# A change to a kernel

A Trainium2 kernel in Tile for eight cores. Each change is traced through the code before it is run; then its result is given, and at the end why.

## The inputs

From the reference program:

~~~python
D_MODEL = 1024
BATCH = 1
SEQ = 512
DEPTH = 1
HEAD_DIM = 64
RWKV_HEADS = 8
RWKV_WIDTH = RWKV_HEADS * HEAD_DIM
ATT_Q_HEADS = 8
ATT_KV_HEADS = 2
ATT_GROUP = ATT_Q_HEADS // ATT_KV_HEADS
ATT_WIDTH = ATT_Q_HEADS * HEAD_DIM
KV_WIDTH = ATT_KV_HEADS * HEAD_DIM
WINDOW = 128
BLOCK = 128
DECAY_LORA = 32
ICLR_LORA = 32
GATE_LORA = 96
D_FF = 2816
N_BRANCH = 2
RMS_EPS = 1e-6
GN_EPS = 64e-5
RWKV_COLS = 3 * RWKV_WIDTH + DECAY_LORA + ICLR_LORA + GATE_LORA
ATT_COLS = ATT_WIDTH + 2 * KV_WIDTH
GATE_COLS = N_BRANCH * D_MODEL
IN_COLS = RWKV_COLS + ATT_COLS + GATE_COLS
kernel_name = "rwkv7_swa_sink_macaron_hybrid"
_first_inputs = setup_float32
_narrow_inputs = setup_float32
~~~

The reference program's inputs, by name, type and shape, before any split over the cores:

~~~text
x: bfloat16 [1, 512, 1024]
ffn1_norm: bfloat16 [1, 1024]
ffn1_w_gate: bfloat16 [1, 1024, 2816]
ffn1_w_up: bfloat16 [1, 1024, 2816]
ffn1_w_down: bfloat16 [1, 2816, 1024]
mix_norm: bfloat16 [1, 1024]
w_in: bfloat16 [1, 1024, 4512]
rwkv_mu: bfloat16 [1, 1696]
rwkv_w0: bfloat16 [1, 512]
rwkv_w_lora_up: bfloat16 [1, 32, 512]
rwkv_a0: bfloat16 [1, 512]
rwkv_a_lora_up: bfloat16 [1, 32, 512]
rwkv_g_lora_up: bfloat16 [1, 96, 512]
rwkv_k_k: bfloat16 [1, 512]
rwkv_k_a: bfloat16 [1, 512]
rwkv_r_k: bfloat16 [1, 8, 64]
rwkv_ln_w: bfloat16 [1, 512]
rwkv_ln_b: bfloat16 [1, 512]
attn_q_norm: bfloat16 [1, 64]
attn_k_norm: bfloat16 [1, 64]
attn_sinks: bfloat16 [1, 8]
w_branch_rwkv: bfloat16 [1, 512, 1024]
w_branch_attn: bfloat16 [1, 512, 1024]
w_out: bfloat16 [1, 1024, 1024]
ffn2_norm: bfloat16 [1, 1024]
ffn2_w_gate: bfloat16 [1, 1024, 2816]
ffn2_w_up: bfloat16 [1, 1024, 2816]
ffn2_w_down: bfloat16 [1, 2816, 1024]
final_norm: bfloat16 [1, 1024]
~~~

## The kernel

This version passes the check below. Parts that the changes do not touch are left out, as marked.

~~~python
import contextlib
from concourse import mybir, bass
RG = [list(range(8))]
BF = mybir.dt.bfloat16
F32 = mybir.dt.float32
U16 = mybir.dt.uint16
ACT = mybir.ActivationFunctionType
OP = mybir.AluOpType
AX = mybir.AxisListType
EXP_SET = "exp_and_others"
D, T, FF, NW = 1024, 512, 352, 800
MT = [(0, 128), (128, 128), (256, 96)]
# ... lines 13 to 25 left out
def kernel(tc, ins, outs):
    nc = tc.nc
    mm = nc.tensor.matmul
    act = nc.scalar.activation
    V, G = nc.vector, nc.gpsimd
    with tc.sbuf_pool(name="sb", bufs=1) as sb, tc.sbuf_pool(name="tmp", bufs=2) as tp, tc.psum_pool(
        name="psb", bufs=6
    ) as ppb, tc.psum_pool(name="psa", bufs=2) as ppa:
        def bank(name, dt=F32, tag="b"):
            pool = ppb if tag == "b" else ppa
            return pool.tile([128, 512] if dt == F32 else [128, 1024], dt, name=name, tag=tag)
# ... lines 37 to 49 left out
        ident = const_mask("ident", [128, 128], BF, [([[-1, 128]], OP.is_equal, 0, 1)])
        ones = sb.tile([128, 128], BF, name="ones")
# ... lines 52 to 58 left out
        mhalf = sb.tile([128, 8], F32, name="mhalf")
        V.memset(mhalf[:], -0.5)
        identf = sb.tile([128, 128], F32, name="identf")
# ... lines 62 to 67 left out
        def load_ffn(f, after=None):
            ds = []
            for nm in ("gate", "up"):
                t = sb.tile([128, 8, FF], BF, name=f"{f}{nm}", tag=f"w{nm}")
                src = ins[f"{f}_w_{nm}"][0].rearrange("(k p) f -> p k f", p=128)
# ... lines 73 to 90 left out
        xo = sb.tile([64, D], BF, name="xo")
        nc.sync.dma_start(xo[:], ins["x"][0, bass.ds(pid * 64, 64), :])
        win = sb.tile([128, 8, NW], BF, name="win")
# ... lines 94 to 97 left out
        brow = sb.tile([1, 768], BF, name="brow")
# ... lines 99 to 116 left out
        nc.sync.dma_start(win[:, :, 352:416], wsrc[:, :, bass.ds(pid * 64 + 1696, 64)])
        kvh = nc.sync.snap(pid // 4)
        nc.sync.dma_start(win[:, :, 416:480], wsrc[:, :, bass.ds(kvh * 64 + 2208, 64)])
        nc.sync.dma_start(win[:, :, 480:544], wsrc[:, :, bass.ds(kvh * 64 + 2336, 64)])
        for j in range(2):
            nc.sync.dma_start(
                win[:, :, 544 + j * 128 : 672 + j * 128], wsrc[:, :, bass.ds(pid * 128 + 2464 + j * 1024, 128)]
            )
        frow = sb.tile([1, D], BF, name="frow")
        nc.sync.dma_start(frow[:], ins["final_norm"][0:1, :])
# ... lines 127 to 131 left out
        G.tensor_tensor(dsh[:], dsh[:], ident[:], OP.subtract)
        amask = sb.tile([128, 256], F32, name="amask")
        G.memset(amask[:], 0.0)
        G.affine_select(out=amask[:], in_=amask[:], pattern=[[1, 256]], compare_op=OP.is_gt, fill=-1e30, base=0, channel_multiplier=-1)
        G.affine_select(out=amask[:], in_=amask[:], pattern=[[-1, 256]], compare_op=OP.is_ge, fill=-1e30, base=128, channel_multiplier=1)
        sel = sb.tile([128, 4, 64], BF, name="sel")
        G.memset(sel[:], 0.0)
        pw_out = {}
        for n in ("LakT", "AT0", "A0", "MrbT", "MrkT"):
            pw_out[n] = sb.tile([128, 4, 128], BF, name=n)
            G.memset(pw_out[n][:], 0.0)
        def bc(ap, n=4):
            return ap.unsqueeze(1).to_broadcast([ap.shape[0], n, ap.shape[1]])
        E_ = mybir.EngineType
# ... lines 146 to 151 stand in the diff
                n_ = src.shape[-1]
                mm(wu[:, 0:n_], lhsT=ident[:], rhs=src, start=True, stop=True, skip_group_check=True)
        wu0 = bank("wu0", tag="a")
        for _ in range(8):
            mm(wu0[:], lhsT=ones[:], rhs=onew[:], start=True, stop=True, skip_group_check=True)
        cols = sb.tile([128, 32], F32, name="cols")
        rt_ps = bank("rt_ps", BF, "a")
        nc.tensor.transpose(rt_ps[:, 0:8], rows[0:8, :], ident[0:8, 0:8])
        V.tensor_copy(cols[:, 0:8], rt_ps[:, 0:8])
# ... lines 161 to 163 left out
        for i in range(4):
            junk = tp.tile([128, D], BF, name="junk", tag="j2")
            act(junk[:], xt[i][:], ACT.Square, accum_out=ss1[:, i : i + 1])
            for k in range(8):
                nc.tensor.transpose(
                    xps[k // 2][:, (k % 2) * 512 + i * 128 : (k % 2) * 512 + i * 128 + 128],
                    xt[i][:, k * 128 : k * 128 + 128],
                    ident[:],
                )
# ... lines 173 to 186 stand in the diff
            for i in range(4):
                V.tensor_scalar(dg1[:, i, :], identf[:], rs1[:, i : i + 1], None, OP.mult)
# ... lines 189 to 202 stand in the diff
                    if nm == "gate":
                        tg = sb.tile([128, T], F32, name="tg", tag=f"ft{mi}")
                        V.tensor_tensor(tg[0:mn, :], p[0:mn, :], rb[0:mn, :], OP.mult)
                        act(tg[0:mn, :], tg[0:mn, :], ACT.Silu)
                        V.scalar_tensor_tensor(tg[0:mn, :], tg[0:mn, :], 0.5, rb[0:mn, :], OP.mult, OP.mult)
# ... lines 208 to 295 stand in the diff
                hb[:].rearrange("p t k -> p k t"), pv,
                cols[:, gcol + half * 4 : gcol + half * 4 + 4].unsqueeze(2).to_broadcast([128, 4, 64]), OP.mult,
# ... lines 298 to 316 stand in the diff
            dg = sb.tile([64, 64], F32, name="dg")
            V.tensor_scalar(dg[:], identf[0:64, 0:64], rs[:], None, OP.mult)
            pr_ = bank("prb2", tag="a")
            mm(pr_[:, 0:64], lhsT=onef[0:64, :], rhs=dg[:], start=True, stop=True)
# ... lines 321 to 343 stand in the diff
            return ev1[k // 4][:, i * 128 : i * 128 + 128, k % 4]
        def hall(k):
            return ev1[k // 4][:, :, k % 4]
        def t4(name, dt=BF):
            return sb.tile([128, 4, 64], dt, name=name)
        def b4(ap):
            return ap.unsqueeze(2).to_broadcast([128, 4, 64])
        def flat(t):
            return t[:].rearrange("p a b -> p (a b)")
# ... lines 353 to 364 stand in the diff
        gths = [sb.tile([128, T], F32, name=f"gth{j}", tag=f"ft{j}") for j in range(2)]
        def gate_act(j):
            act(gths[j][:], gths[j][:], ACT.Tanh, scale=0.5)
# ... lines 368 to 385 stand in the diff
        V.memset(lt[64:65, :], 1.0)
        V.memset(shp1[:, 0:1], 0.0)
        V.tensor_tensor(shp1[:, 1 : T + 1], pl1[0:64, :], rbf[0:64, :], OP.mult)
        rt = sb.tile([128, 4], F32, name="rt")
# ... lines 390 to 405 stand in the diff
        for i in range(4):
            mm(pza[:, i * 128 : i * 128 + 128], lhsT=lt[:, i * 128 : i * 128 + 128], rhs=wza[:], start=(i == 0), stop=(i == 3))
        pgt = [bank("pgt0", tag="a"), None]
        gate_mm(pgt[0], 0, range(4))
        pds = []
        for j in range(2):
            pd_ = bank("pds")
            pds.append(pd_)
            mm(pd_[:, 0:384], lhsT=dsh[:], rhs=pm_[:, 2 * j : 2 * j + 2, :].rearrange("p a b -> p (a b)"), start=True, stop=False)
            if j == 0:
                mm(pd_[:, 192:384], lhsT=esh[:], rhs=pm_[:, 0, :], start=False, stop=True)
            else:
# ... lines 418 to 423 stand in the diff
        aa = t4("aa", F32)
        V.tensor_scalar(aa[:], th[:, :, 64:128], 1.0, 0.5, OP.add, OP.mult)
        lwf = flat(lw)
        pc1 = bank("pc1")
# ... lines 428 to 431 left out
        mm(pc2[0:64, 256:512], lhsT=ones[:, 0:64], rhs=lwf, start=True, stop=True)
# ... lines 433 to 435 left out
        for j in range(2):
            V.tensor_tensor(
                rkv[:, 2 * j : 2 * j + 2, :], rkv[:, 2 * j : 2 * j + 2, :], pds[j][:, 0:384].rearrange("p (a b) -> p a b", a=2), OP.add
            )
        r_, k_, v_ = rkv[:, :, 0:64], rkv[:, :, 64:128], rkv[:, :, 128:192]
        kkr = t4("kkr", F32)
        V.tensor_tensor(kkr[:], k_, bc(KK), OP.mult)
        E2 = sb.tile([128, 2, 4, 64], BF, name="E2")
        act(E2[:].rearrange("p c a b -> p (c a b)"), pc1[:], ACT.Exp)
        kq = t4("kq", F32)
        act(kq[:], kkr[:], ACT.Square)
        En = t4("En")
        act(flat(En), pc1[:, 256:512], ACT.Exp, scale=-1.0)
        Er = t4("Er")
        act(flat(Er), pc2[:, 0:256], ACT.Exp)
# ... lines 451 to 504 left out
        def pair_mask(p, mask, name):
            o = pw_out[name]
            V.copy_predicated(o[:], bc(mask[:].bitcast(U16)), p[:].rearrange("p (a b) -> p a b", a=4))
# ... lines 508 to 513 left out
        act(gths[1][:], pgt[1][:], ACT.Copy)
        gate_act(0)
        G.tensor_tensor(gths[1][:], gths[1][:], rbf, OP.mult)
# ... lines 517 to 522 left out
        shp2 = sb.tile([96, T + 1], F32, name="shp2")
        sho2 = sb.tile([96, T], F32, name="sho2", tag="x2")
        G.memset(shp2[:, 0:1], 0.0)
        act(shp2[:, 1 : T + 1], pl2[0:96, :], ACT.Copy)
        G.tensor_tensor(shp2[:, 1 : T + 1], shp2[:, 1 : T + 1], rbf[0:96, :], OP.mult)
        pqk = [None, None]
        def qk_mm(j, part=None):
            if not part:
                pqk[j] = bank(f"pqk{j}", tag="a")
            for ii in range(2) if part is None else (part,):
                for k in range(8):
                    mm(
# ... lines 535 to 541 stand in the diff
                i = 2 * j + ii
                act(vb[:, i, :], pqk[j][:, ii * 192 + 128 : ii * 192 + 192], ACT.Copy, scale=rt[:, i : i + 1])
        def qk_red(j):
            V.tensor_reduce(qf[:, 2 * j : 2 * j + 2, :], qsq[j][:].rearrange("p a (c b) -> p a c b", c=2), AX.X, OP.add)
        rt2 = rt[:].unsqueeze(2).to_broadcast([128, 4, 2])
        def qk_norm():
            V.tensor_tensor(qf[:], qf[:], rt2, OP.mult)
            V.tensor_tensor(qf[:], qf[:], rt2, OP.mult)
            V.tensor_scalar(qf[:], qf[:], 1.0 / 64, 1e-6, OP.mult, OP.add)
            G.tensor_tensor(qf[:].rearrange("p a c -> p (a c)"), qf[:].rearrange("p a c -> p (a c)"), mhalf[:, 0:8], OP.pow)
            G.tensor_tensor(qf[:], qf[:], rt2, OP.mult)
        def qk_scale(j):
            for ii in range(2):
                for c in range(2):
                    i = 2 * j + ii
                    V.scalar_tensor_tensor(
                        qb[:, i, c, :], pqk[j][:, ii * 192 + c * 64 : ii * 192 + c * 64 + 64], qf[:, i, c : c + 1],
                        bcv[:, 384 + c * 64 : 448 + c * 64], OP.mult, OP.mult,
                    )
        qkT = sb.tile([64, 2, T], BF, name="qkT", tag="x3")
        def qk_transpose(c):
            pqt = bank("pqt", BF, "a")
# ... lines 564 to 570 stand in the diff
            pscs[j] = psc
            for ii in range(2):
                i = 2 * j + ii
                if i == 0:
                    mm(psc[:, 128:256], lhsT=qkT[:, 0, 0:128], rhs=qkT[:, 1, 0:128], start=True, stop=True)
                else:
                    mm(
                        psc[:, ii * 256 : ii * 256 + 256], lhsT=qkT[:, 0, i * 128 : i * 128 + 128],
                        rhs=qkT[:, 1, i * 128 - 128 : i * 128 + 128], start=True, stop=True,
                    )
# ... lines 581 to 604 stand in the diff
            V.reciprocal(den[:], den[:])
            for i in range(4):
                V.tensor_scalar(pr[:, i, :], pr[:, i, :], den[:, i : i + 1], None, OP.mult)
        prT = sb.tile([128, 4, 2, 128], BF, name="prT", tag="recv1")
        yA = sb.tile([128, 8, 64], BF, name="yA")
        def attend():
            ppt = bank("ppt", BF, "a")
            for i in range(4):
                for c in range(2):
                    if i or c:
                        nc.tensor.transpose(
                            ppt[:, i * 256 + c * 128 : i * 256 + c * 128 + 128], pr[:, i, c * 128 : c * 128 + 128], ident[:]
                        )
            act(prT[:].rearrange("p a c b -> p (a c b)")[:, 128:1024], ppt[:, 128:1024], ACT.Copy)
            po = bank("po", tag="a")
            first = True
            for i in range(4):
                for c in range(2):
                    if i == 0 and c == 0:
                        continue
                    mm(
                        po[64:128, i * 128 : i * 128 + 128], lhsT=vb[:, i - 1 + c, :], rhs=prT[:, i, c, :],
                        start=first, stop=(i == 3 and c == 1),
                    )
                    first = False
            act(yA[64:128].rearrange("p a b -> p (a b)"), po[64:128, :], ACT.Copy)
# ... lines 631 to 633 left out
        a2a(0, gall[:].rearrange("p r j t -> p r (j t)"), gsrc[:].rearrange("p s j t -> p s (j t)"))
        X = sb.tile([128, 4, 128], BF, name="X")
        st = []
        for s in range(2):
            px = bank(f"px{s}")
            pxv = px[:, 0:256].rearrange("p (a b) -> p a b", a=2)
            mm(pxv[:, :, 0:64], lhsT=ident[:], rhs=TR1[:, 2 * s : 2 * s + 2, 0:64], start=True, stop=True, skip_group_check=True)
            for ii in range(2):
                i = 2 * s + ii
                mm(pxv[:, ii, 64:128], lhsT=LakT[:, i, :], rhs=vc[:, i, :], start=False, stop=True, skip_group_check=True)
            st.append([px, pxv, AT[:, 2 * s : 2 * s + 2, :], A[:, 2 * s : 2 * s + 2, :]])
        def cp(eng, o, i):
            if eng == "a":
                act(o, i, ACT.Copy)
            else:
                V.tensor_copy(o, i)
        yR = sb.tile([64, 8, 64], BF, name="yR")
        sgb = sb.tile([96, T], BF, name="sgb")
        Bh, Kh = t4("Bh"), t4("Kh")
        dP = sb.tile([64, 2, 64], F32, name="dP")
        gt, gl, rkk, qv = t4("gt", F32), t4("gl", F32), t4("rkk", F32), t4("qv", F32)
# ... lines 655 to 682 stand in the diff
                act(sho2[:], shp2[:, 0:T], ACT.Copy, scale=cols[0:96, 25:26])
                G.tensor_tensor(Kh[:], k2[:], Er[:], OP.mult)
                G.tensor_tensor(Bh[:], bbr[:], Er[:], OP.mult)
                G.tensor_tensor(Bh[:], Bh[:], b4(kin[:]), OP.mult)
            elif lev == 1:
                qk_mm(1, 1)
                V.scalar_tensor_tensor(sho2[:], shp2[:, 1 : T + 1], icol[0:96, 1:2], sho2[:], OP.mult, OP.add)
                G.tensor_tensor(rkk[:], r_, k2[:], OP.mult)
                G.tensor_tensor(rkk[:], rkk[:], bc(RK), OP.mult)
            elif lev == 2:
                qk_sq(1)
                act(sho2[:], sho2[:], ACT.Tanh, scale=0.5)
                qk_red(1)
                qk_norm()
                V.tensor_reduce(bon[:], rkk[:], AX.X, OP.add)
                G.tensor_scalar(sgb[:], sho2[:], 1.0, 0.5, OP.add, OP.mult)
            elif lev == 3:
                G.tensor_tensor(dP[:], Pc[:], bc(ident[0:64, 0:64], 2), OP.mult)
                G.tensor_tensor(qv[:], v_, b4(bon[:]), OP.mult)
                G.tensor_tensor(qv[:], qv[:], bc(bcl[:, 64:128]), OP.add)
            elif lev == 4:
# ... lines 704 to 707 left out
                act(flat(gt), pg_[:, 0:256], ACT.Copy)
                G.tensor_tensor(gl[:], gt[:], bc(bcl[:, 0:64]), OP.mult)
                G.tensor_tensor(qv[:], qv[:], gt[:], OP.mult)
            elif lev == 5:
# ... lines 712 to 732 left out
        S = sb.tile([64, 3, 64], F32, name="S")
# ... lines 734 to 749 left out
        for i in range(4):
            y = pY[:, i * 64 : i * 64 + 64]
            mm(y, lhsT=MrkT[:, i, :], rhs=vc[:, i, :], start=(i == 0), stop=True, skip_group_check=True)
            mm(y, lhsT=MrbT[:, i, :], rhs=Z(i), start=False, stop=True, skip_group_check=True)
        state(2)
        scores(0)
        for i in range(1, 4):
            mm(
                pY[:, i * 64 : i * 64 + 64], lhsT=QT[:, i, :], rhs=Sb[:, i - 1, :],
                start=False, stop=True, skip_group_check=True,
# ... lines 760 to 764 left out
        act(ysq[:], pYv, ACT.Square)
        yss = sb.tile([128, 4], F32, name="yss")
        V.tensor_reduce(yss[:], ysq[:], AX.X, OP.add)
        V.tensor_scalar(yss[:], yss[:], 1.0 / 64, 64e-5, OP.mult, OP.add)
        yrs = sb.tile([128, 4], F32, name="yrs")
        G.tensor_tensor(yrs[:], yss[:], mhalf[:, 0:4], OP.pow)
# ... lines 771 to 774 left out
        yo = t4("yo")
        V.tensor_tensor(yo[:], yg[:], qv[:], OP.add)
        row_max()
        pyt = bank("pyt", BF)
        for i in range(4):
            nc.tensor.transpose(pyt[0:64, i * 128 : i * 128 + 128], yo[:, i, :], ident[:])
# ... lines 781 to 791 stand in the diff
        wo = sb.tile([128, 8, D], BF, name="wo")
        late(nc.sync.dma_start(wo[:], ins["w_out"][0].rearrange("(k p) d -> p k d", p=128)), gate_inst)
        load_ffn("ffn2", gate_inst)
# ... lines 795 to 801 stand in the diff
            for dt in dts:
                for r in range(8):
                    mm(
                        p[:, (dt - d0) * 64 : (dt - d0) * 64 + 64], lhsT=wb[wsl, r, dt * 128 : dt * 128 + 128], rhs=yt[wsl, r, :],
                        start=(dt == d0 and r == 0), stop=True, skip_group_check=True,
                    )
        def gated(p, j, half, name, c0=None):
            c0 = half * 256 if c0 is None else c0
            m = sb.tile([128, 4, 64], BF, name=f"{name}{half}")
            V.tensor_tensor(
                m[:], p[:, c0 : c0 + 256].rearrange("p (k t) -> p k t", k=4),
                gall[:, half * 4 : half * 4 + 4, j, :], OP.mult,
            )
            return m
        def proj_out(ms, ks, dts):
            for k in ks:
                for dt in dts:
                    mm(
                        ps2[dt // 4][:, dt % 4 * 64 : dt % 4 * 64 + 64], lhsT=wo[:, k, dt * 128 : dt * 128 + 128], rhs=ms[k // 4][:, k % 4, :],
                        start=False, stop=True, skip_group_check=True,
                    )
        branch(pR, slice(0, 64), yRll, range(8))
        mR = [gated(pR, 0, h, "mR") for h in range(2)]
        proj_out(mR, range(8), range(8))
        mA = []
        for h in range(2):
            branch(pA[h], slice(64, 128), yAll, range(4 * h, 4 * h + 4), 4 * h)
            mA.append(gated(pA[h], 1, h, "mA", 0))
# ... lines 830 to 876 stand in the diff
~~~

## The check

Each version is built for the chip and then run in the instruction-level simulator with its race detector on. The run must end, and the outputs must be finite and agree with the reference within bounds. A version can fail by a data race, a semaphore race, a deadlock, NaN or inf, wrong values, a read of memory that it has not written, or a refusal by the build. The simulator fills memory that was never written with NaN and refuses most reads of bytes that still belong to an earlier tile. Tile gives a tile its slot at its first write; tiles of one tag take their slots in the order in which the code first writes them, while other ready work may be reordered; a deadlock over slots is found when the kernel is built.

## Change 1, to the kernel above

~~~diff
--- before.py
+++ after.py
@@ -146,6 +146,12 @@
         order = tc.manual_schedule(engines={E_.PE, E_.Activation, E_.DVE, E_.Pool})
         order.__enter__()
         selb = sb.tile([128, 16], F32, name="selb")
+        V.tensor_reduce(selb[:], ident[:].rearrange("p (r q) -> p q r", r=8), AX.X, OP.add)
+        for i in range(4):
+            V.tensor_copy(sel[:, i, i * 16 : i * 16 + 16], selb[:])
+        pairm = sb.tile([128, 2, 64], F32, name="pairm")
+        for h in range(2):
+            V.tensor_tensor(pairm[:, h, :], identf[:, 0:64], identf[:, 64:128], OP.add)
         def warm(src, n):
             wu = bank("wu", tag="a")
             for _ in range(n):
@@ -173,14 +179,14 @@
         rs1 = sb.tile([128, 4], F32, name="rs1")
         V.tensor_scalar(ss1[:], ss1[:], 1.0 / D, 1e-6, OP.mult, OP.add)
         G.tensor_tensor(rs1[:], ss1[:], mhalf[:, 0:4], OP.pow)
-        xn = sb.tile([128, 8, T], BF, name="xn", tag="xn")
+        xn = [sb.tile([128, 4, T], BF, name=f"xn{h}", tag=f"xe{h}") for h in range(2)]
         for k in range(8):
             src = xps[k // 2][:, (k % 2) * 512 : (k % 2) * 512 + 512]
             if k % 2 == 1:
-                act(xn[:, k, :], src, ACT.Copy, scale=cols[:, k : k + 1])
+                act(xn[k // 4][:, k % 4, :], src, ACT.Copy, scale=cols[:, k : k + 1])
             else:
-                V.tensor_scalar(xn[:, k, :], src, cols[:, k : k + 1], None, OP.mult)
-        rb1 = sb.tile([128, T], F32, name="rb1", tag="rb")
+                V.tensor_scalar(xn[k // 4][:, k % 4, :], src, cols[:, k : k + 1], None, OP.mult)
+        rb1 = sb.tile([128, T], F32, name="rb1")
         def make_rb1():
             dg1 = sb.tile([128, 4, 128], F32, name="dg1", tag="f2a")
             prb = bank("prb", tag="a")
@@ -189,14 +195,25 @@
                 mm(prb[:, i * 128 : i * 128 + 128], lhsT=onef[:], rhs=dg1[:, i, :], start=(i == 0), stop=(i == 3))
             act(rb1[:], prb[:], ACT.Copy)
         hs_last = [None]
-        def ffn(f, rhs, rb, recv, first=None, tok=False):
+        def ffn(f, rhs, rb, recv, cc, first=None, khalf=False):
             ps_, hs, sgs = {}, [], []
+            for mi in range(3):
+                ps_["gate", mi] = bank(f"pgate{mi}")
+            for ks in (range(4), range(4, 8)) if khalf else ():
+                for mi, (m0, mn) in enumerate(MT):
+                    for k in ks:
+                        mm(
+                            ps_["gate", mi][0:mn, :], lhsT=w[f + "gate"][:, k, m0 : m0 + mn], rhs=rhs(k),
+                            start=(k == 0), stop=(k == 7),
+                        )
             for nm in ("gate", "up"):
                 for mi, (m0, mn) in enumerate(MT):
-                    p = bank(f"p{nm}{mi}")
-                    ps_[nm, mi] = p
-                    for k in range(8):
-                        mm(p[0:mn, :], lhsT=w[f + nm][:, k, m0 : m0 + mn], rhs=rhs(k), start=(k == 0), stop=(k == 7))
+                    if nm == "up":
+                        ps_[nm, mi] = bank(f"p{nm}{mi}")
+                    p = ps_[nm, mi]
+                    if nm == "up" or not khalf:
+                        for k in range(8):
+                            mm(p[0:mn, :], lhsT=w[f + nm][:, k, m0 : m0 + mn], rhs=rhs(k), start=(k == 0), stop=(k == 7))
                     if first is not None:
                         first()
                         first = None
@@ -208,88 +225,62 @@
                         sgs.append(tg)
                     else:
                         h = sb.tile([128, T], BF, name=f"ffh{mi}")
-                        if tok:
-                            V.tensor_tensor(
-                                h[0:mn, :].rearrange("p (i s q) -> p s i q", i=4, s=8),
-                                sgs[mi][0:mn, :].rearrange("p (s i q) -> p s i q", i=4, s=8),
-                                p[0:mn, :].rearrange("p (s i q) -> p s i q", i=4, s=8), OP.mult,
-                            )
-                        else:
-                            V.tensor_tensor(h[0:mn, :], sgs[mi][0:mn, :], p[0:mn, :], OP.mult)
+                        V.tensor_tensor(
+                            h[0:mn, :].rearrange("p (i s q) -> p s i q", i=4, s=8),
+                            sgs[mi][0:mn, :].rearrange("p (s i q) -> p s i q", i=4, s=8),
+                            p[0:mn, :].rearrange("p (s i q) -> p s i q", i=4, s=8), OP.mult,
+                        )
                         hs.append(h)
                         hs_last[0] = hs[0]
-            with tc.collective(replica_groups=RG, shared_outs=[recv[0][:], recv[1][:]], sems=2) as cc:
-                for half in range(2):
-                    part = sb.tile([128, 8, 4, 64], BF, name=f"part{half}")
-                    for q in range(4):
-                        dt = half * 4 + q
-                        pd = bank("pd", tag="ab"[dt % 2])
+            for q in range(4):
+                part = sb.tile([128, 4, 256], BF, name=f"part{q}")
+                for a in range(2):
+                    pd = bank("pd", tag="ab"[a])
+                    for ii in range(2):
+                        i = 2 * a + ii
                         for mi, (m0, mn) in enumerate(MT):
-                            if tok:
-                                lhsT = hs[mi][0:mn, q * 128 : q * 128 + 128]
-                                rhs_ = w[f + "down"][0:mn, mi, half * 512 : half * 512 + 512]
-                            else:
-                                lhsT = w[f + "down"][0:mn, mi, dt * 128 : dt * 128 + 128]
-                                rhs_ = hs[mi][0:mn, :]
-                            mm(pd[:], lhsT=lhsT, rhs=rhs_, start=(mi == 0), stop=(mi == 2))
-                        if tok:
-                            dst, srcv = part[:].rearrange("p s q t -> p (s q t)")[:, q * 512 : q * 512 + 512], pd[:]
-                        else:
-                            dst, srcv = part[:, :, q, :], pd[:].rearrange("p (s t) -> p s t", s=8)
-                        if q % 2 == 0:
-                            act(dst, srcv, ACT.Copy)
-                        else:
-                            V.tensor_copy(dst, srcv)
-                    if tok:
-                        inc = cc.remote_dma_broadcast_einops(
-                            recv[half][:].rearrange("p i d -> p (i d)"), part[:].rearrange("p s q t -> p (s q t)"),
-                            remote_sem=cc.sems[half], rearrange="R (S q) F -> S (R q) F",
-                        )
+                            mm(
+                                pd[:, ii * 256 : ii * 256 + 256], lhsT=hs[mi][0:mn, i * 128 : i * 128 + 128],
+                                rhs=w[f + "down"][0:mn, mi, q * 256 : q * 256 + 256], start=(mi == 0), stop=(mi == 2),
+                            )
+                    dst = part[:, 2 * a : 2 * a + 2, :].rearrange("p i d -> p (i d)")
+                    if a == 0:
+                        V.tensor_copy(dst, pd[:])
                     else:
-                        inc = cc.remote_dma_broadcast_einops(
-                            recv[half][:].rearrange("p r q t -> p r (q t)"), part[:].rearrange("p s q t -> p s (q t)"),
-                            remote_sem=cc.sems[half], rearrange="R P S F -> S P R F",
-                        )
-                    cc.wait_inc(cc.sems[half], inc, acquire=[recv[half][:]])
-        recv = [sb.tile([128, 8, 4, 64], BF, name=f"recv{h}", tag=f"recv{h}") for h in range(2)]
-        ffn("ffn1", lambda k: xn[:, k, :], rb1, recv, make_rb1)
+                        act(dst, pd[:], ACT.Copy)
+                inc = cc.remote_dma_broadcast_einops(
+                    recv[q][:].rearrange("p i d -> p (i d)"), part[:].rearrange("p i d -> p (i d)"),
+                    remote_sem=cc.sems[q], rearrange="R (S q) F -> S (R q) F",
+                )
+                cc.wait_inc(cc.sems[q], inc, acquire=[recv[q][:]])
+        def new_recv(n):
+            return [sb.tile([128, 4, 256], BF, name=f"recv{n}{q}", tag=f"recv{q}") for q in range(4)]
+        def new_every(n):
+            return (
+                [sb.tile([128, T, 4], BF, name=f"ev{n}{h}", tag=f"ev{h}" if n == 1 else f"xe{h}") for h in range(2)],
+                sb.tile([128, 8, 64], F32, name=f"rbn{n}"),
+            )
+        recv = new_recv(1)
+        ev1, rbm = new_every(1)
+        c1s = contextlib.ExitStack()
+        c1 = c1s.enter_context(
+            tc.collective(replica_groups=RG, shared_outs=[t[:] for t in (*recv, *ev1, rbm)], sems=7)
+        )
+        ffn("ffn1", lambda k: xn[k // 4][:, k % 4, :], rb1, recv, c1, make_rb1)
         rt_ps2 = bank("rt_ps2", BF, "a")
         nc.tensor.transpose(rt_ps2[:, 0:32], rows[:], ident[0:32, 0:32])
         V.tensor_copy(cols[:, 8:32], rt_ps2[:, 8:32])
         icol = sb.tile([128, 2], F32, name="icol")
         V.tensor_scalar(icol[:], cols[:, 24:26], -1.0, 1.0, OP.mult, OP.add)
         nc.scalar.preload_act_table_set(EXP_SET)
-        V.tensor_reduce(selb[:], ident[:].rearrange("p (r q) -> p q r", r=8), AX.X, OP.add)
-        for i in range(4):
-            V.tensor_copy(sel[:, i, i * 16 : i * 16 + 16], selb[:])
-        pb1 = bank("pb1", tag="b")
-        mm(pb1[:], lhsT=ones[0:1, :], rhs=brow[:, 0:512], start=True, stop=True)
-        bcv = sb.tile([128, 512], BF, name="bcv")
-        act(bcv[:], pb1[:], ACT.Copy)
-        pb2 = bank("pb2", tag="b")
-        mm(pb2[:, 0:129], lhsT=ones[0:1, :], rhs=brow[:, 512:641], start=True, stop=True)
-        bcl = sb.tile([128, 129], F32, name="bcl")
-        act(bcl[:], pb2[:, 0:129], ACT.Copy)
-        MU, KK, KA, RK, QN, KN = (bcv[:, a:b] for a, b in ((0, 192), (192, 256), (256, 320), (320, 384), (384, 448), (448, 512)))
-        fnb = sb.tile([64, D], BF, name="fnb")
-        for hh in range(2):
-            pb3 = bank("pb3", tag="b")
-            mm(pb3[0:64, :], lhsT=ones[0:1, 0:64], rhs=frow[:, hh * 512 : hh * 512 + 512], start=True, stop=True)
-            act(fnb[:, hh * 512 : hh * 512 + 512], pb3[0:64, :], ACT.Copy)
         ps1 = [bank(f"ps1{h}") for h in range(2)]
         for k in range(8):
             mm(
                 ps1[k // 4][:, k % 4 * 64 : k % 4 * 64 + 64], lhsT=xo[:, k * 128 : k * 128 + 128], rhs=ident[0:64, 0:64],
                 start=(k % 4 == 0), stop=True, skip_group_check=True,
             )
-        warm(hs_last[0][:], 6)
-        def new_every(n):
-            return (
-                [sb.tile([128, T, 4], BF, name=f"ev{n}{h}", tag=f"ev{h}") for h in range(2)],
-                sb.tile([128, 8, 64], F32, name=f"rb{n}", tag="rb"),
-            )
         hb_last = [None]
-        def send_half(cc, ps, half, gcol, ev, sq):
+        def send_half(cc, s0, ps, half, gcol, ev, sq):
             pv = ps[half][:, 0:256].rearrange("p (k t) -> p k t", k=4)
             hb = sb.tile([128, 64, 4], BF, name=f"hb{half}")
             V.tensor_tensor(
@@ -298,19 +289,17 @@
             )
             inc = cc.remote_dma_broadcast_einops(
                 ev[half][:].rearrange("p (r t) k -> p r (t k)", r=8), hb[:].rearrange("p t k -> p (t k)"),
-                remote_sem=cc.sems[half], repeat="R p f -> S p R f",
-            )
-            cc.wait_inc(cc.sems[half], inc, acquire=[ev[half][:]])
+                remote_sem=cc.sems[s0 + half], repeat="R p f -> S p R f",
+            )
+            cc.wait_inc(cc.sems[s0 + half], inc, acquire=[ev[half][:]])
             hb_last[0] = hb
             act(sq[:, half * 4 : half * 4 + 4, :], pv, ACT.Square)
-        def send_rstd(cc, sq, rb, nwarm=0, extra=None):
+        def send_rstd(cc, s0, sq, rb, nwarm=0):
             pm = bank("pm", tag="a")
             for k in range(8):
                 mm(pm[0:64, 0:1], lhsT=sq[:, k, :], rhs=dcol[:], start=(k == 0), stop=(k == 7))
             if nwarm:
                 warm(hb_last[0][:].rearrange("p t k -> p (t k)"), nwarm)
-            if extra is not None:
-                extra()
             rs = sb.tile([64, 1], F32, name="rs")
             V.tensor_scalar(rs[:], pm[0:64, 0:1], 1e-6, None, OP.add)
             G.tensor_tensor(rs[:], rs[:], mhalf[0:64, 0:1], OP.pow)
@@ -321,23 +310,43 @@
             rl = sb.tile([128, 64], F32, name="rl")
             V.tensor_copy(rl[:], pr_[:, 0:64])
             inc = cc.remote_dma_broadcast_einops(
-                rb[:], rl[:], remote_sem=cc.sems[2], repeat="R p f -> S p R f"
-            )
-            cc.wait_inc(cc.sems[2], inc, acquire=[rb[:]])
-        ev1, rbm = new_every(1)
+                rb[:], rl[:], remote_sem=cc.sems[s0 + 2], repeat="R p f -> S p R f"
+            )
+            cc.wait_inc(cc.sems[s0 + 2], inc, acquire=[rb[:]])
         x1f = sb.tile([128, 512], F32, name="x1f")
         sq1 = sb.tile([128, 8, 64], BF, name="sq", tag="sq")
-        with tc.collective(replica_groups=RG, shared_outs=[ev1[0][:], ev1[1][:], rbm[:]], sems=3) as cc:
-            for half in range(2):
-                for r in range(8):
-                    mm(
-                        ps1[half][:, 0:256], lhsT=ident[:],
-                        rhs=recv[half][:, r, :, :].rearrange("p q t -> p (q t)"),
-                        start=False, stop=True, skip_group_check=True,
-                    )
-                send_half(cc, ps1, half, 8, ev1, sq1)
-            send_rstd(cc, sq1, rbm, 7)
-        warm(hb_last[0][:].rearrange("p t k -> p (t k)"), 10)
+        def sum_shard(q):
+            for e in range(2):
+                o = ps1[q // 2][:, (2 * q + e) % 4 * 64 : (2 * q + e) % 4 * 64 + 64]
+                for i in range(4):
+                    mm(o, lhsT=recv[q][:, i, e * 128 : e * 128 + 128], rhs=sel[:, i, :], start=False, stop=True, skip_group_check=True)
+        sum_shard(0)
+        sum_shard(1)
+        send_half(c1, 4, ps1, 0, 8, ev1, sq1)
+        pb1 = bank("pb1", tag="b")
+        mm(pb1[:], lhsT=ones[0:1, :], rhs=brow[:, 0:512], start=True, stop=True)
+        bcv = sb.tile([128, 512], BF, name="bcv")
+        act(bcv[:], pb1[:], ACT.Copy)
+        pb2 = bank("pb2", tag="b")
+        mm(pb2[:, 0:129], lhsT=ones[0:1, :], rhs=brow[:, 512:641], start=True, stop=True)
+        bcl = sb.tile([128, 129], F32, name="bcl")
+        act(bcl[:], pb2[:, 0:129], ACT.Copy)
+        MU, KK, KA, RK, QN, KN = (bcv[:, a:b] for a, b in ((0, 192), (192, 256), (256, 320), (320, 384), (384, 448), (448, 512)))
+        fnb = sb.tile([128, 512], BF, name="fnb")
+        pb3 = bank("pb3", tag="b")
+        for hh in range(2):
+            mm(
+                pb3[hh * 64 : hh * 64 + 64, :], lhsT=ones[0:1, 0:64], rhs=frow[:, hh * 512 : hh * 512 + 512],
+                start=True, stop=True,
+            )
+        act(fnb[:], pb3[:], ACT.Copy)
+        warm(bcv[:], 3)
+        sum_shard(2)
+        sum_shard(3)
+        send_half(c1, 4, ps1, 1, 8, ev1, sq1)
+        send_rstd(c1, 4, sq1, rbm, 7)
+        c1s.close()
+        warm(hb_last[0][:].rearrange("p t k -> p (t k)"), 8)
         for h in range(2):
             act(x1f[:, h * 256 : h * 256 + 256], ps1[h][:, 0:256], ACT.Copy)
         def htok(k, i):
@@ -353,12 +362,13 @@
         def gate_mm(p, j, ks):
             for k in ks:
                 mm(p[:], lhsT=win[:, k, 544 + j * 128 : 672 + j * 128], rhs=hall(k), start=(k == 0), stop=(k == 7))
-        gsrc = sb.tile([128, 8, 2, 64], BF, name="gsrc")
+        gsrc = sb.tile([128, 8, 2, 64], BF, name="gsrc", tag="frow")
         gall = sb.tile([128, 8, 2, 64], BF, name="gall")
         yAll = sb.tile([128, 8, 64], BF, name="yAll")
         yRll = sb.tile([64, 8, 64], BF, name="yRll")
+        ev2, rb2 = new_every(2)
         ycc = contextlib.ExitStack()
-        cy = ycc.enter_context(tc.collective(replica_groups=RG, shared_outs=[gall[:], yAll[64:128], yRll[:]], sems=3))
+        cy = ycc.enter_context(tc.collective(replica_groups=RG, shared_outs=[gall[:], yAll[64:128], yRll[:], ev2[0][:], ev2[1][:], rb2[:]], sems=6))
         def a2a(n, dst, src):
             inc = cy.remote_dma_broadcast_einops(dst, src, remote_sem=cy.sems[n], rearrange="R P S F -> S P R F")
             cy.wait_inc(cy.sems[n], inc, acquire=[dst])
@@ -368,18 +378,25 @@
             G.tensor_scalar(gsrc[:, :, j, :], gths[j][:].rearrange("p (s t) -> p s t", s=8), 1.0, 0.5, OP.add, OP.mult)
         rbf = rbm[:].rearrange("p r t -> p (r t)")
         pl1 = bank("pl1")
-        for k in range(8):
-            mm(pl1[0:64, :], lhsT=win[:, k, 192:256], rhs=hall(k), start=(k == 0), stop=(k == 7))
+        prk = [bank(f"prk{j}") for j in range(2)]
+        def pl1_mm(ks):
+            for k in ks:
+                mm(pl1[0:64, :], lhsT=win[:, k, 192:256], rhs=hall(k), start=(k == 0), stop=(k == 7))
+        def prk_mm(j, ks):
+            for ii in range(2):
+                for k in ks:
+                    mm(
+                        prk[j][:, ii * 192 : ii * 192 + 192], lhsT=htok(k, 2 * j + ii), rhs=win[:, k, 0:192],
+                        start=(k == 0 and ii == 0), stop=True, skip_group_check=True,
+                    )
+        pl1_mm(range(4))
+        prk_mm(0, range(4))
+        pl1_mm(range(4, 8))
+        prk_mm(0, range(4, 8))
         prt = bank("prt", tag="a")
         for i in range(4):
             mm(prt[:, i : i + 1], lhsT=rbf[0:1, i * 128 : i * 128 + 128], rhs=onef[0:1, 0:1], start=(i == 0), stop=(i == 3))
-        prk = [bank(f"prk{j}") for j in range(2)]
-        for i in range(4):
-            for k in range(8):
-                mm(
-                    prk[i // 2][:, (i % 2) * 192 : (i % 2) * 192 + 192], lhsT=htok(k, i), rhs=win[:, k, 0:192],
-                    start=(k == 0), stop=(k == 7),
-                )
+        prk_mm(1, range(8))
         shp1 = sb.tile([64, T + 1], F32, name="shp1")
         sho1 = sb.tile([64, T], F32, name="sho1", tag="x0")
         lt = sb.tile([65, T], BF, name="lt")
@@ -390,16 +407,14 @@
         gate_inst = V.tensor_copy(rt[:], prt[:, 0:4])
         act(sho1[:], shp1[:, 0:T], ACT.Copy, scale=cols[0:64, 24:25])
         V.scalar_tensor_tensor(sho1[:], shp1[:, 1 : T + 1], icol[0:64, 0:1], sho1[:], OP.mult, OP.add)
-        pm_ = sb.tile([128, 4, 192], BF, name="pmu")
-        rkv = sb.tile([128, 4, 192], F32, name="rkv", tag="recv0")
+        pm_ = sb.tile([128, 4, 192], BF, name="pmu", tag="brow")
+        rkv = sb.tile([128, 4, 192], F32, name="rkv")
         def prk_src(i):
             return prk[i // 2][:, (i % 2) * 192 : (i % 2) * 192 + 192]
         for i in (0, 1):
             act(rkv[:, i, :], prk_src(i), ACT.Copy, scale=rt[:, i : i + 1])
         act(lt[0:32, :], sho1[0:32, :], ACT.Tanh)
         V.tensor_copy(lt[32:64, :], sho1[32:64, :])
-        for i in (2, 3):
-            act(rkv[:, i, :], prk_src(i), ACT.Copy, scale=rt[:, i : i + 1])
         for i in range(4):
             V.scalar_tensor_tensor(pm_[:, i, :], prk_src(i), rt[:, i : i + 1], MU, OP.mult, OP.mult)
         pza = bank("pza")
@@ -418,6 +433,8 @@
                 mm(pd_[:, 0:384], lhsT=esh[:], rhs=pm_[:, 1:3, :].rearrange("p a b -> p (a b)"), start=False, stop=True)
         th = sb.tile([128, 4, 128], F32, name="th", tag="f2a")
         act(flat(th), pza[:], ACT.Tanh, scale=0.5)
+        for i in (2, 3):
+            act(rkv[:, i, :], prk_src(i), ACT.Copy, scale=rt[:, i : i + 1])
         lw = sb.tile([128, 4, 64], BF, name="lw")
         CW = -0.5 * 0.6065306597126334
         V.tensor_scalar(lw[:], th[:, :, 0:64], 1.0, CW, OP.add, OP.mult)
@@ -535,7 +552,7 @@
                         pqk[j][:, ii * 192 : ii * 192 + 192], lhsT=htok(k, 2 * j + ii), rhs=win[:, k, 352:544],
                         start=(k == 0), stop=(k == 7),
                     )
-        qsq = [sb.tile([128, 2, 128], F32, name=f"qsq{j}") for j in range(2)]
+        qsq = [sb.tile([128, 2, 128], F32, name=f"qsq{j}", tag=f"part{2 + j}") for j in range(2)]
         def qk_sq(j):
             act(qsq[j][:], pqk[j][:, 0:384].rearrange("p (a b) -> p a b", a=2)[:, :, 0:128], ACT.Square)
             for ii in range(2):
@@ -564,7 +581,7 @@
             for i in range(4):
                 nc.tensor.transpose(pqt[0:64, i * 128 : i * 128 + 128], qb[:, i, c, :], ident[:])
             act(qkT[:, c, :], pqt[0:64, 0:512], ACT.Copy)
-        sc = sb.tile([128, 4, 256], F32, name="sc", tag="part0")
+        sc = [sb.tile([128, 2, 256], F32, name=f"sc{j}", tag=f"part{j}") for j in range(2)]
         pscs = [None, None]
         def scores(j):
             psc = bank("psc", tag="a")
@@ -581,24 +598,25 @@
         def masked(j):
             psc = pscs[j]
             if j == 0:
-                G.memset(sc[:, 0, 0:128], -1e30)
-                V.tensor_tensor(sc[:, 0, 128:256], psc[:, 128:256], amask[:, 128:256], OP.add)
-                V.tensor_tensor(sc[:, 1, :], psc[:, 256:512], amask[:], OP.add)
+                G.memset(sc[0][:, 0, 0:128], -1e30)
+                V.tensor_tensor(sc[0][:, 0, 128:256], psc[:, 128:256], amask[:, 128:256], OP.add)
+                V.tensor_tensor(sc[0][:, 1, :], psc[:, 256:512], amask[:], OP.add)
             else:
-                V.tensor_tensor(sc[:, 2:4, :], psc[:].rearrange("p (a b) -> p a b", a=2), bc(amask[:], 2), OP.add)
+                V.tensor_tensor(sc[1][:], psc[:].rearrange("p (a b) -> p a b", a=2), bc(amask[:], 2), OP.add)
         mx = sb.tile([128, 4], F32, name="mx")
         snk8 = sb.tile([128, 1], F32, name="snk8")
         nmx = sb.tile([128, 4], F32, name="nmx")
-        pr = sb.tile([128, 4, 256], BF, name="pr")
+        pr = sb.tile([128, 4, 256], BF, name="pr", tag="xo")
         den = sb.tile([128, 4], F32, name="den")
         esk = sb.tile([128, 4], F32, name="esk")
         def row_max():
-            V.tensor_reduce(mx[:], sc[:], AX.X, OP.max)
+            for j in range(2):
+                V.tensor_reduce(mx[:, 2 * j : 2 * j + 2], sc[j][:], AX.X, OP.max)
             V.tensor_scalar(snk8[:], bcl[:, 128:129], 8.0, None, OP.mult)
             V.tensor_scalar(nmx[:], mx[:], snk8[:], -0.125, OP.max, OP.mult)
         def exps(js):
             for i in js:
-                act(pr[:, i, :], sc[:, i, :], ACT.Exp, bias=nmx[:, i : i + 1], scale=0.125, accum_out=den[:, i : i + 1])
+                act(pr[:, i, :], sc[i // 2][:, i % 2, :], ACT.Exp, bias=nmx[:, i : i + 1], scale=0.125, accum_out=den[:, i : i + 1])
         def probs():
             act(esk[:], nmx[:], ACT.Exp, bias=bcl[:, 128:129])
             V.tensor_tensor(den[:], den[:], esk[:], OP.add)
@@ -655,28 +673,34 @@
         bon = sb.tile([128, 4], F32, name="bon")
         pws = {}
         for lev in range(7):
+            cur, xbs, nx = [(t_[1], t_[2], t_[3]) for t_ in st], [], []
             for s in range(2):
-                px, pxv, ATs, As = st[s]
-                xb = tp.tile([128, 2, 128], BF, name="xb", tag=f"xb{s}")
-                nat = na = nxt = None
+                _, ATs, As = cur[s]
+                nat = na = None
                 if lev < 6:
                     nat = bank("nat")
                     for ii in range(2):
                         mm(nat[:, ii * 128 : ii * 128 + 128], lhsT=As[:, ii, :], rhs=ATs[:, ii, :], start=True, stop=True)
-                    if lev < 5:
-                        na = bank("na")
-                        for ii in range(2):
-                            mm(na[:, ii * 128 : ii * 128 + 128], lhsT=ATs[:, ii, :], rhs=As[:, ii, :], start=True, stop=True)
+                if lev < 5:
+                    na = bank("na")
+                    for ii in range(2):
+                        mm(na[:, ii * 128 : ii * 128 + 128], lhsT=ATs[:, ii, :], rhs=As[:, ii, :], start=True, stop=True)
+                nx.append((nat, na))
+            for s in range(2):
+                xb = tp.tile([128, 2, 128], BF, name="xb", tag=f"xb{s}")
+                xbs.append(xb)
+                cp("av"[s], flat(xb), st[s][0][:, 0:256])
+                if lev < 6:
                     nxt = tp.tile([128, 4, 128], BF, name="nxt", tag=f"nxt{s}")
                     st[s][2], st[s][3] = nxt[:, 0:2, :], nxt[:, 2:4, :]
-                cp("a" if s == 0 else "v", flat(xb), px[:, 0:256])
-                if nat is not None:
                     nf = flat(nxt)
-                    cp("v" if s == 0 else "a", nf[:, 0:256], nat[:, 0:256])
-                    if na is not None:
-                        cp("a" if s == 0 else "v", nf[:, 256:512], na[:, 0:256])
+                    cp("va"[s], nf[:, 0:256], nx[s][0][:, 0:256])
+                    if lev < 5:
+                        cp("av"[s], nf[:, 256:512], nx[s][1][:, 0:256])
+            for s in range(2):
+                pxv, ATs, _ = cur[s]
                 for ii in range(2):
-                    mm(pxv[:, ii, :], lhsT=ATs[:, ii, :], rhs=xb[:, ii, :], start=False, stop=True, skip_group_check=True)
+                    mm(pxv[:, ii, :], lhsT=ATs[:, ii, :], rhs=xbs[s][:, ii, :], start=False, stop=True, skip_group_check=True)
             if lev == 0:
                 qk_mm(1, 0)
                 qk_red(0)
@@ -781,11 +805,10 @@
         act(yR[:].rearrange("p a b -> p (a b)"), pyt[0:64, 0:512], ACT.Copy)
         a2a(2, yRll[:], yR[:])
         exps(range(4))
-        warm(yo[:].rearrange("p a b -> p (a b)"), 14)
+        warm(yo[:].rearrange("p a b -> p (a b)"), 10)
         probs()
         attend()
         a2a(1, yAll[64:128], yA[64:128])
-        ycc.close()
         wb = sb.tile([128, 8, D], BF, name="wb")
         late(nc.sync.dma_start(wb[64:128, :, :], ins["w_branch_attn"][0].rearrange("(r p) d -> p r d", p=64)), gate_inst)
         late(nc.sync.dma_start(wb[0:64, :, :], ins["w_branch_rwkv"][0].rearrange("(r p) d -> p r d", p=64)), gate_inst)
@@ -795,7 +818,6 @@
         pA = [bank(f"pA{h}", tag="a") for h in range(2)]
         pR = bank("pR")
         ps2 = [bank(f"ps2{h}") for h in range(2)]
-        ev2, rb2 = new_every(2)
         for h in range(2):
             mm(ps2[h][:, 0:256], lhsT=identf[:], rhs=x1f[:, h * 256 : h * 256 + 256], start=True, stop=True, skip_group_check=True)
         def branch(p, wsl, yt, dts, d0=0):
@@ -830,47 +852,49 @@
         proj_out(mA, range(4), range(8))
         x2f = sb.tile([128, 512], F32, name="x2f", tag="x1f")
         sq2 = sb.tile([128, 8, 64], BF, name="sq2", tag="sq")
-        with tc.collective(replica_groups=RG, shared_outs=[ev2[0][:], ev2[1][:], rb2[:]], sems=3) as cc:
-            for half in range(2):
-                proj_out(mA, range(4, 8), range(4 * half, 4 * half + 4))
-                send_half(cc, ps2, half, 16, ev2, sq2)
+        for half in range(2):
+            proj_out(mA, range(4, 8), range(4 * half, 4 * half + 4))
+            send_half(cy, 3, ps2, half, 16, ev2, sq2)
+        for h in range(2):
+            act(x2f[:, h * 256 : h * 256 + 256], ps2[h][:, 0:256], ACT.Copy)
+        send_rstd(cy, 3, sq2, rb2, 4)
+        ycc.close()
+        recv2 = new_recv(2)
+        oall = [sb.tile([128, 8, 256], BF, name=f"oall{h}", tag=f"ev{h}") for h in range(2)]
+        c2s = contextlib.ExitStack()
+        c2 = c2s.enter_context(tc.collective(replica_groups=RG, shared_outs=[t[:] for t in (*recv2, *oall)], sems=6))
+        ffn("ffn2", lambda k: ev2[k // 4][:, :, k % 4], rb2[:].rearrange("p r t -> p (r t)"), recv2, c2, khalf=True)
+        x3 = bank("x3")
+        for dt in range(8):
+            hp = dt // 4 * 64
+            mm(
+                x3[hp : hp + 64, dt % 4 * 128 : dt % 4 * 128 + 128], lhsT=x2f[:, dt * 64 : dt * 64 + 64], rhs=identf[:],
+                start=(dt % 4 == 0), stop=True, skip_group_check=True,
+            )
+        for q in range(4):
+            hp = q // 2 * 64
+            for i in range(4):
+                mm(
+                    x3[hp : hp + 64, q % 2 * 256 : q % 2 * 256 + 256], lhsT=sel[:, i, :], rhs=recv2[q][:, i, :],
+                    start=False, stop=True, skip_group_check=True,
+                )
+        fss = sb.tile([128, 1], F32, name="fss")
+        fj = tp.tile([128, 512], F32, name="fj", tag="j2")
+        act(fj[:], x3[:], ACT.Square, accum_out=fss[:])
+        pf = bank("pf", tag="a")
+        mm(pf[:, 0:1], lhsT=pairm[:].rearrange("p a b -> p (a b)"), rhs=fss[:], start=True, stop=True)
+        fr = sb.tile([128, 1], F32, name="fr")
+        V.tensor_scalar(fr[:], pf[:, 0:1], 1.0 / D, 1e-6, OP.mult, OP.add)
+        G.tensor_tensor(fr[:], fr[:], mhalf[:, 0:1], OP.pow)
+        ob = sb.tile([128, 512], BF, name="ob")
+        odst = outs[0][0].rearrange("(r p) (h c x) -> h c p r x", p=64, h=2, c=2)
+        for c in range(2):
+            cs = slice(c * 256, c * 256 + 256)
+            V.scalar_tensor_tensor(ob[:, cs], x3[:, cs], fr[:], fnb[:, cs], OP.mult, OP.mult)
+            inc = c2.remote_dma_broadcast_einops(oall[c][:], ob[:, cs], remote_sem=c2.sems[4 + c], repeat="R p f -> S p R f")
+            c2.wait_inc(c2.sems[4 + c], inc, acquire=[oall[c][:]])
+        c2s.close()
+        for c in range(2):
             for h in range(2):
-                act(x2f[:, h * 256 : h * 256 + 256], ps2[h][:, 0:256], ACT.Copy)
-            send_rstd(cc, sq2, rb2)
-        x3 = [bank(f"x3{h}") for h in range(2)]
-        for dt in range(8):
-            mm(
-                x3[dt // 4][0:64, dt % 4 * 128 : dt % 4 * 128 + 128], lhsT=x2f[:, dt * 64 : dt * 64 + 64], rhs=identf[:],
-                start=(dt % 4 == 0), stop=True, skip_group_check=True,
-            )
-        recv2 = [sb.tile([128, 4, 512], BF, name=f"recv2{h}", tag=f"recv{h}") for h in range(2)]
-        ffn("ffn2", lambda k: ev2[k // 4][:, :, k % 4], rb2[:].rearrange("p r t -> p (r t)"), recv2, tok=True)
-        oall = [sb.tile([64, 8, 512], BF, name=f"oall{h}", tag="wb" if h == 0 else "xn") for h in range(2)]
-        odst = outs[0][0].rearrange("(r p) d -> p r d", p=64)
-        with tc.collective(replica_groups=RG, shared_outs=[oall[0][:], oall[1][:]], sems=2) as cc:
-            for half in range(2):
-                for i in range(4):
-                    mm(x3[half][0:64, :], lhsT=sel[:, i, :], rhs=recv2[half][:, i, :], start=False, stop=True, skip_group_check=True)
-            fss = sb.tile([64, 2], F32, name="fss")
-            for half in range(2):
-                fj = tp.tile([64, 512], F32, name="fj", tag="j2")
-                act(fj[:], x3[half][0:64, :], ACT.Square, accum_out=fss[:, half : half + 1])
-            fs = sb.tile([64, 1], F32, name="fs")
-            V.tensor_tensor(fs[:], fss[:, 0:1], fss[:, 1:2], OP.add)
-            V.tensor_scalar(fs[:], fs[:], 1.0 / D, 1e-6, OP.mult, OP.add)
-            fr = sb.tile([64, 1], F32, name="fr")
-            G.tensor_tensor(fr[:], fs[:], mhalf[0:64, 0:1], OP.pow)
-            ob = sb.tile([64, D], BF, name="ob")
-            for half in range(2):
-                V.scalar_tensor_tensor(
-                    ob[:, half * 512 : half * 512 + 512], x3[half][0:64, :], fr[:], fnb[:, half * 512 : half * 512 + 512],
-                    OP.mult, OP.mult,
-                )
-            for h in range(2):
-                inc = cc.remote_dma_broadcast_einops(
-                    oall[h][:], ob[:, h * 512 : h * 512 + 512], remote_sem=cc.sems[h], repeat="R p f -> S p R f"
-                )
-                cc.wait_inc(cc.sems[h], inc, acquire=[oall[h][:]])
-        for h in range(2):
-            nc.sync.dma_start(odst[:, :, h * 512 : h * 512 + 512], oall[h][:])
+                (nc.sync if h else nc.scalar).dma_start(odst[h, c], oall[c][h * 64 : h * 64 + 64])
         order.__exit__(None, None, None)
~~~

### Trace

1. Hunks in order.
- `selb`/`sel` building moves ahead of ffn1; new `pairm` [128,2,64] F32.
- `xn` becomes two [128,4,T] tiles under `xe0`/`xe1`; `rb1` loses tag `rb`.
- `ffn` takes a collective `cc` and `khalf`; gate banks are named up front; always token-major; four quarter `part{q}`/`recv{q}`.
- One collective `c1` (7 semaphores) holds recv, ev1 and rbm; `send_half`/`send_rstd` take an offset `s0`; `sum_shard` replaces the identity sum; `fnb` becomes [128,512].
- `gsrc` goes under `frow`; `cy` has 6 semaphores and also holds ev2, rb2; `prk` is split in k-halves.
- `pm_` goes under `brow`; `rkv` gets its own slot; rows 2, 3 of its copy move after `th`.
- `qsq` goes under `part2/3`, `sc` is split under `part0/1`, `pr` goes under `xo`.
- The seven-level loop does both `s` together.
- `ycc.close()` moves after ev2; ffn2 and the tail use `c2` (6 semaphores), `x3` on 128 partitions, `oall` under `ev{h}`.

2. Are `sel` and `pairm` defined from written data? `G.memset(sel[:], 0.0)` stands before the hunk. selb[p,q] sums ident[p, r*16+q], so it is 1 where p%16==q; the four copies place it in columns 0-15, 16-31, 32-48 exclusive, 48-63. `pairm` needs `identf`; its writer is in lines 62 to 67, left out, but `make_rb1` reads it too. Both inputs of the add start at partition 0, so the quadrant hang that the Trainium skill describes under "VectorE: DVE Perf Modes" cannot arise.

3. Token order in `ffn`. `h` stores token s*64+i*16+q at column i*128+s*16+q. For i=0 the lhsT columns 0-127 put s*16+q on output partitions. `R (S q) F -> S (R q) F` sends partitions S*16..S*16+15 to core S, landing at R*16. `sum_shard(0)`, e=0, i=3: lhsT `recv[0][:, 3, 0:128]`, rhs `sel[:, 3, :]` gives [128 features, 64 tokens], filling tokens 48-63 and adding zeros elsewhere. q=1,e=1 goes to ps1[0] columns 192-255, feature block 3; q=3,e=1 to ps1[1] columns 192-255, block 7. This matches the residual placed at `k % 4 * 64`.

4. Does the second group in `pd` destroy the first? `start=(mi == 0)` for ii=1 clears the bank's written-bits, not its data. The page "PSUM — Partial Sum Buffer" says only bits are cleared; group ii=0 has had its mi=2 matmul and receives nothing more. It closes. Copies cover 512 columns of each pd: a=0 into rows 0, 1 and a=1 into rows 2, 3 of `part`.

5. `khalf`: for mi 0, 1, 2 with k 0-3, then k 4-7, in three different banks; start at k=0 and stop at k=7. The later loop skips gate matmuls by `if nm == "up" or not khalf`. For ffn1 the generator is `()`. Three gate plus three up banks is six, the count of `psb`; gate banks free once their `tg` product is read, and `x3` now comes after ffn2, so nothing else there holds a bank for good.

6. `prk_mm`: j=0, ks 0-3: ii=0,k=0 starts; ii=1,k=0 has start False on columns 192-383 whose bits are clear, so it overwrites. k=1 adds. The second call, k 4-7, never starts and adds. `prk_mm(1, range(8))` is likewise right. pl1 lies in another bank.

7. Shared slots, in writing order.
- `xe0`: xn0, ev2[0]; both 4096 bytes; xn's last read is ffn1's up matmul.
- `ev0`: ev1[0], oall[0]; 4096 each; the last printed ev1 read, `qk_mm(1, 1)`, is at level 1, before `c2` opens.
- `recv1`: recv, prT, recv2; 2048 each; prT is read in `attend()`, before `new_recv(2)`.
- `part0`: part, sc[0], part; 2048 each. `part2`: part, qsq (1024), part.
- `brow` 1536 bytes equals pmu; brow is last read for pb2, before pm_ is written. `frow`, 2048, equals gsrc; `xo`, 2048, equals pr, xo being read into ps1.
No later tile of a tag is written before an earlier one in code order. A reader of brow columns above 641 in left-out lines cannot be excluded, but none is printed.

8. Space. Additions: rb1/rbn1/rbn2 split 4096, pairm 512, rkv 3072. Removals: qsq 2048, fnb 1024, gsrc 2048, pmu 1536, pr 2048, ob 1024. The net is about minus 2 KiB.

9. Can the level loop run out of banks? px0 and px1 hold two; nat0, na0, nat1, na1 take the other four, exactly six. Level 0: PE fills all four, ACT/DVE copy xb, then nat and na, then PE accumulates. Level 1's nat0 needs a slot freed by level 0's copies, and those wait on nothing later in PE order. Level 4 may take another bank for `pg_` (left out), after the copies of that level. Level 5 has no na; level 6 neither. `cur` is taken before `st[s][2]` changes, so level L uses its own ATs. Level 5 reads As, written at level 4 under `if lev < 5`; level 6 reads only ATs. `nxt` has two slots: the write at level 2 needs level 0's nxt free, last read by level 1's accumulation, which depends on level 1's xb. No cycle.

10. The moved ACT copies of rkv rows 2, 3 follow `th`, which needs pza. PE reaches pza after lt (DVE, and ACT's tanh, which stands earlier). The pds matmuls need pm_, a DVE product. V's add on rkv comes later in code. No circular wait; bank count pl1, prk0, prk1, pza, pds0, pds1 is six with pl1 already read.

11. Shared outputs are now read inside an open collective: `sum_shard(0)` before `c1s.close()`, `branch(pR, ...)` before `ycc.close()`. Is the read ordered after arrival? Each has `cc.wait_inc(cc.sems[q], inc, acquire=[recv[q][:]])` before the read in code, so the acquire stands as the write that the read depends on. Semaphores: c1 uses 0-3, 4, 5, 6; cy 0, 2, 1, 3, 4, 5; c2 0-3, 4, 5. Within its collective each serves one transfer, so no index there counts two. How the builder treats a read before the close is not printed; the Trainium skill does not say.

12. Tail. x3: dt=0 starts on partitions 0-63, dt=4 on 64-127. The same PSUM page gives the clear as the written quadrants only, so the second start leaves quadrants 0-1 alone. Sums with q=3: hp=64, columns 256-511, features 768-1023, matching dt 6, 7. pf[m] = fss[m%64] + fss[m%64+64]; dividing by D is right. fnb's lower half holds features 0-511 and its upper half 512-1023, agreeing. odst splits d as h*512+c*256+x; `oall[c][h*64 : h*64+64]` is [64,8,256]. Right. The multiply takes one PSUM input.

13. Moved names: `cols[:, 8:32]` is written before send_half; bcv precedes `warm(bcv[:], 3)`; MU is defined before pm_; ev2 precedes `cy`. All hold.

14. Weighing: no fault was met. The riskiest access is the read of `recv[q]` and `yRll` inside open collectives; `wait_inc` with `acquire` closes it. The next is the exact fit of six banks in the level loop, which step 9 closes. The forecast is a pass.

Verdict before the run: it passes the check (chance of passing: 77 in 100).

### Result

The version passed the check.

## Why change 1 passed

A near version deadlocked:

~~~text
concourse.bass_interp.DeadlockException: Deadlock detected!
Tile rb1_301 (needed by I-333, InstActivation from kernel.py::196) is waiting for a slot of tag 'rb1' (without tag= or offset=, a tile's tag is its name) of pool 'sb' (bufs=1); all of that tag's slots are held by rb1_308.
If the tiles on a line above must be live at the same time, raise bufs= for their tag or give some of them another tag.
Core 0, ins I-335, InstTensorTensor from kernel.py::222 deadlocked waiting for instruction I-333, InstActivation from kernel.py::196 to complete in instruction I-335
[cut]
~~~

From that version to this one:

~~~diff
--- before.py
+++ after.py
@@ -259,5 +259,5 @@
             return (
                 [sb.tile([128, T, 4], BF, name=f"ev{n}{h}", tag=f"ev{h}" if n == 1 else f"xe{h}") for h in range(2)],
-                sb.tile([128, 8, 64], F32, name=f"rb{n}"),
+                sb.tile([128, 8, 64], F32, name=f"rbn{n}"),
             )
         recv = new_recv(1)
~~~

The easiest place to break is the slot of `rb1`. The change drops tag `rb` from `rb1 = sb.tile([128, T], F32, name="rb1")`, and the message states the rule: without tag= a tile's tag is its name, in pool `sb` with bufs=1. The line that keeps it right is `sb.tile([128, 8, 64], F32, name=f"rbn{n}")`: rbm becomes `rbn1` and has its own slot.

In the near version the name was `f"rb{n}"`, so rbm was a second tile of tag `rb1`. The change also lists `rbm` in the shared_outs of `c1`, opened before `ffn("ffn1", ...)`. Rbm (rb1_308, the only other tile of that tag) thus holds the only slot before `make_rb1` runs `act(rb1[:], prb[:], ACT.Copy)`, which by the hunk headers is line 196, so I-333, the write of rb1_301. I-335, on line 222 the multiply by `rb`, waits for it. Rbm is released only after its readers, which follow ffn1's result: a cycle.

Before the change both tiles shared tag `rb`, but the collective naming rbm opened after ffn1 had read rb1, so the slot passed on in order.

On a chip. No chip run of this version is shown, and a pass in the simulator leaves that open.

The trace in hindsight. The forecast was right. The named near fault was not reached, however: step 7 lists the slots shared through a written tag= but does not compare the names of untagged tiles with each other, and step 8 counts "rb1/rbn1/rbn2 split 4096" (three slots of 2048 for one, correct) without asking whether the untagged names differ. Step 14 ranks reads inside open collectives and the six-bank fit instead. The pass settles step 11's doubt for the simulator: the later reads of a buffer in `acquire=` wait for its count, and the collective need not be closed first. It also settles there the doubts resting on left-out lines: the writer of identf in step 2, brow's readers in step 7, `pg_` in step 9.

To carry over. When a change drops a tile's tag and opens a collective earlier, compare every untagged tile name in the bufs=1 pool, names built by f-strings included, with the tiles in shared_outs. Two tiles under one name share one slot, and the collective may claim it before the other tile's first write.
